# A change to a kernel

A Trainium2 kernel in Tile. Each change is traced through the code before it is run; then its result is given, and at the end why.

## The inputs

From the reference program:

~~~python
D_MODEL = 1024
BATCH = 1
SEQ = 256
DEPTH = 1
CHUNK = 64
Q_BLOCK = 128
MIX_WIDTH = D_MODEL
POOL_WIDTH = MIX_WIDTH // 2
POOL_WINDOWS = (2, 4, 8, 16)
POOL_GROUPS = len(POOL_WINDOWS)
POOL_GROUP_DIM = POOL_WIDTH // POOL_GROUPS
ATTN_WIDTH = MIX_WIDTH - POOL_WIDTH
DIFF_HEAD_DIM = 64
V_HEAD_DIM = 2 * DIFF_HEAD_DIM
N_DIFF_HEADS = ATTN_WIDTH // V_HEAD_DIM
IN_WIDTH = POOL_WIDTH + 3 * ATTN_WIDTH
D_FF = 2816
CONV_WIDTH = 3
ROPE_THETA = 10000.0
EPS = 1e-6
D_MIX = 2 * D_MODEL
SSD_WIDTH = D_MIX // 2
SSD_HEAD_DIM = 64
SSD_HEADS = SSD_WIDTH // SSD_HEAD_DIM
SSD_GROUPS = 2
SSD_STATE = 128
SSD_CONV = 4
SSD_XBC = SSD_WIDTH + 2 * SSD_GROUPS * SSD_STATE
ML_WIDTH = D_MIX - SSD_WIDTH
ML_HEADS = 8
ML_HEAD_DIM = ML_WIDTH // ML_HEADS
ML_CONV = 4
IN_COLS = (SSD_WIDTH + SSD_XBC + SSD_HEADS) + (4 * ML_WIDTH + 2 * ML_HEADS)
MOE_GROUPS = 4
EXPERTS_PER_GROUP = 8
N_EXPERTS = MOE_GROUPS * EXPERTS_PER_GROUP
TOP_K = 2
D_EXPERT = D_MODEL // 2
STAB_INIT = -1e30
def setup_inputs(seed=0):
    out = dict(first_inputs(seed))
    for name, value in second_inputs(seed + 1).items():
        if name != "x":
            out[name + "_2"] = value
    return out
def setup_inputs(seed=0):
    import zlib
    import numpy as np
    out = dict(_drawn_inputs(seed))
    spreads = {}
    factors = {'lambda_k2': 4.926,
     'conv_b': 2.695,
     'ml_conv_b_2': 3.43,
     'ml_i_bias_2': 64.0,
     'ml_norm_w_2': 12.517,
     'router_e_b_2': 24.151,
     'norm_f_w_2': 8.023,
     'lambda_q1': 3.803,
     'ssd_conv_b_2': 4.544,
     'ssd_norm_w_2': 4.34,
     'norm2_w_2': 3.085,
     'router_g_b_2': 5.183}
    for name, (base, spread) in spreads.items():
        noise = np.random.default_rng([zlib.crc32(name.encode()), seed]).standard_normal(out[name].shape)
        drawn = base * np.exp(spread * noise) if base else spread * noise
        out[name] = __import__('jax').numpy.asarray(drawn.astype(out[name].dtype))
    for name, factor in factors.items():
        out[name] = (out[name] * factor).astype(out[name].dtype)
    return out
~~~

## The kernel

This version passes the check below. Parts that the changes do not touch are left out, as marked.

~~~python
import contextlib
import math
from contextlib import ExitStack
import numpy as np
import concourse.bass as bass
import concourse.tile as tile
from concourse import mybir
F32 = mybir.dt.float32
F32R = mybir.dt.float32r
BF16 = mybir.dt.bfloat16
I32 = mybir.dt.int32
U32 = mybir.dt.uint32
# ... lines 13 to 15 left out
PSUM = bass.MemoryType.PSUM
# ... lines 17 to 20 left out
T = 256
D = 1024
KC = 8
NG = 22
LAG = 4
# ... lines 26 to 29 left out
NE = 32
CAP = 32
GR = 4
# ... lines 33 to 35 left out
HD_V = 12
# ... lines 37 to 76 left out
class Kern:
# ... lines 78 to 94 left out
    def prep_to(self, h, parts=1, between=None):
        nc = self.nc
        while self.prepped <= min(h, N_HALF - 1):
# ... lines 98 to 100 left out
            hi = self.hp.tile([128, 8, 128], F32R, tag=f"whi{i % 3}", name=f"whi{i}")
            lo = self.hp.tile([128, 8, 128], F32R, tag=f"wlo{i % 3}", name=f"wlo{i}")
# ... lines 103 to 118 left out
    def mm3(self, ps, w, j, x, start, stop):
        nc = self.nc
        hi, lo = w
        xh, xl = x
# ... lines 123 to 125 left out
    def gemm_tile(self, ps, i, xs, start=True, stop=True, first=0, between=None):
# ... lines 127 to 131 left out
    def gemm_late(self, ps, i, xs, after=None):
        hi, lo = self.weights(i, 1)
# ... lines 134 to 142 left out
        for _ in range(n):
# ... lines 144 to 150 left out
    def split(self, pool, tag, src, scale, hi_eng=None):
        nc = self.nc
        n = src.shape[-1]
        hi = pool.tile([128, n], F32R, tag=tag + "h", name=f"{tag}h{self.uid()}")
        lo = pool.tile([128, n], F32R, tag=tag + "l", name=f"{tag}l{self.uid()}")
# ... lines 156 to 158 left out
        else:
            nc.scalar.activation(hi, src, AF.Copy, scale=scale)
            nc.vector.scalar_tensor_tensor(
                lo, in0=src, scalar=scale, in1=hi.bitcast(F32), op0=ALU.mult, op1=ALU.subtract
# ... lines 163 to 203 left out
    def sq_add(self, acc, k, src, scale=None):
# ... lines 205 to 273 left out
        self.ident = self.idr.bitcast(F32)
# ... lines 275 to 315 left out
    def block1(self):
        nc, tc = self.nc, self.tc
        st = ExitStack()
        keep = st.enter_context(tc.tile_pool(name="keep", bufs=1))
        sa = ExitStack()
        bp = sa.enter_context(tc.tile_pool(name="b1", bufs=1))
        b2 = sa.enter_context(tc.tile_pool(name="b1d", bufs=2))
        pg = st.enter_context(tc.tile_pool(name="pg", bufs=2, space=PSUM))
        pt = st.enter_context(tc.tile_pool(name="pt", bufs=2, space=PSUM))
# ... lines 325 to 327 left out
        bp.tile([128, 24], F32, name="offb")
# ... lines 329 to 393 left out
        def scores(g, S):
            q, k = rot["q", g], rot["k", g]
            def step(qb, half):
                c0, L = (0, 128) if qb == 0 else (128, 256)
# ... lines 398 to 408 left out
        def softmax(g, S):
# ... lines 410 to 418 left out
            for r in range(4):
                for qb in range(2):
                    c0, L = (0, 128) if qb == 0 else (128, 256)
# ... lines 422 to 429 left out
            at = bp.tile([128, 2, 384], F32, tag="at", name=f"at{g}")
            for hh in range(2):
                for qb in range(2):
                    c0, L = (0, 128) if qb == 0 else (128, 256)
# ... lines 434 to 440 left out
        def turn(g, at):
            aT = []
            for hh in range(2):
                tp = pt.tile([128, 512], F32, tag="t", name=f"atp{g}{hh}")
                for b in range(3):
                    nc.tensor.transpose(tp[:, b * 128 : b * 128 + 128], at[:, hh, b * 128 : b * 128 + 128], self.ident)
                t = bp.tile([128, 3, 128], F32, name=f"aT{2 * g + hh}")
                nc.scalar.activation(t, tp[:, 0:384].rearrange("p (a b) -> p a b", a=3), AF.Copy)
                aT.append(t)
            return aT
# ... lines 451 to 503 left out
        S = psc.tile([128, 4, 512], F32, tag="S", name="S0")
# ... lines 505 to 508 left out
        S = psc.tile([128, 4, 512], F32, tag="S", name="S1")
# ... lines 510 to 513 left out
        for i in range(4):
            hi, lo = self.weights(HD_V + i)
            hi = hi.rearrange("p (a c) b -> p a (c b)", a=2)
            lo = lo.rearrange("p (a c) b -> p a (c b)", a=2)
            for u in range(2):
                kx = 2 * i + u
                for b in range(2):
                    sl = slice(b * 128, b * 128 + 128)
                    xh, xl = xg[kx][0][:, sl], xg[kx][1][:, sl]
# ... lines 523 to 562 left out
        def heads_out(hp, ot):
            tp = pt.tile([128, 2, T], F32, tag="t", name=f"otp{hp}")
# ... lines 565 to 607 left out
        bp = st.enter_context(tc.tile_pool(name="b1f", bufs=1))
        b2 = st.enter_context(tc.tile_pool(name="b1fd", bufs=2))
# ... lines 610 to 621 left out
        def conv(j):
# ... lines 623 to 636 left out
            sg = b2.tile([128, T], F32, tag="sg", name=f"sg{j}")
# ... lines 638 to 640 left out
            hi = bp.tile([128, T], F32R, tag="ah", name=f"ah{j}", bufs=LAG + 3)
            lo = bp.tile([128, T], F32R, tag="al", name=f"al{j}", bufs=LAG + 3)
# ... lines 643 to 696 left out
    def block2(self):
        nc, tc = self.nc, self.tc
        st = ExitStack()
        bp = st.enter_context(tc.tile_pool(name="b2", bufs=1))
        b2 = st.enter_context(tc.tile_pool(name="b2d", bufs=2))
        pg = st.enter_context(tc.tile_pool(name="pg2", bufs=2, space=PSUM))
        pt = st.enter_context(tc.tile_pool(name="pt2", bufs=2, space=PSUM))
        sm_ = ExitStack()
        pm = sm_.enter_context(tc.tile_pool(name="pm2", bufs=4, space=PSUM, side="right"))
        xh = self.xh2
# ... lines 707 to 741 left out
        def norms():
            for m in range(8):
                for i in range(2):
                    scale = self.c("g_fin", m) if i else 1.0
# ... lines 746 to 801 left out
        def v_step(ch, i):
# ... lines 803 to 805 left out
            hi, lo = self.weights(idx)
            idx += 1
            hi = hi.rearrange("p (a c) b -> p a (c b)", a=2)
            lo = lo.rearrange("p (a c) b -> p a (c b)", a=2)
# ... lines 810 to 817 left out
            if i == 3:
                for b in range(2):
                    nc.scalar.activation(
                        va[b][:, 4 * ch : 4 * ch + 4, 0:128], vps[b].rearrange("p (h d) -> p h d", h=4), AF.Copy,
                        scale=rt2[:, b : b + 1],
# ... lines 823 to 846 left out
        def gates1():
            tp = pt.tile([128, 512], F32, tag="t", name="dtT")
            for b in range(2):
                nc.tensor.transpose(tp[:, b * 32 : b * 32 + 32], dti[0:32, b * 128 : b * 128 + 128], self.ident[0:32, 0:32])
            for b in range(2):
                nc.vector.tensor_scalar(raw[:, b, :], tp[:, b * 32 : b * 32 + 32], rt2[:, b : b + 1], None, op0=ALU.mult)
            nc.vector.tensor_tensor(X[:, :, 0:16], raw[:, :, 0:16], self.c("dtb", 0, 16).unsqueeze(1).broadcast_to([128, 2, 16]), ALU.add)
            nc.vector.scalar_tensor_tensor(
                X[:, :, 16:24], in0=raw[:, :, 24:32], scalar=-1.0,
                in1=self.c("fb", 0, 8).unsqueeze(1).broadcast_to([128, 2, 8]), op0=ALU.mult, op1=ALU.subtract,
            )
            nc.vector.tensor_tensor(ig, raw[:, :, 16:24], self.c("ib", 0, 8).unsqueeze(1).broadcast_to([128, 2, 8]), ALU.add)
# ... lines 859 to 861 left out
            nc.scalar.activation(ye, Xa, AF.Exp, scale=-1.0)
# ... lines 863 to 877 left out
            nc.vector.scalar_tensor_tensor(
                V[:, :, 0:16], in0=spl[:, :, 0:16], scalar=-1.0, in1=an.unsqueeze(1).broadcast_to([128, 2, 16]),
# ... lines 880 to 882 left out
        def split_rows(p0, p1, src, scale):
            nc.scalar.activation(RH[p0:p1, :], src, AF.Copy, scale=scale)
            nc.vector.scalar_tensor_tensor(
                RL[p0:p1, :], in0=src, scalar=scale, in1=RH[p0:p1, :].bitcast(F32), op0=ALU.mult, op1=ALU.subtract
            )
        def gates2():
# ... lines 889 to 900 left out
            nc.vector.tensor_tensor(tmc, C[:, 2, 0:16], C[:, 0, 0:16], ALU.subtract)
            nc.vector.tensor_copy(F_[:, 0, :], C[:, 0, 16:24])
            nc.vector.tensor_tensor(F_[:, 1, :], C[:, 1, 16:24], C[:, 2, 16:24], ALU.add)
            nc.vector.tensor_tensor(e_s, ig, F_, ALU.subtract)
        cm_ = []
        def gates3():
            ep = pt.tile([128, 512], F32, tag="t", name="ep")
            for b in range(2):
                nc.tensor.matmul(
                    ep[32:40, b * 128 : b * 128 + 128], e_s[:, b, :], self.ident, start=True, stop=True, skip_group_check=True
                )
            er = b2.tile([128, T], F32, tag="pr", name="er")
            nc.vector.tensor_copy(er[32:40, :], ep[32:40, 0:T])
# ... lines 914 to 917 left out
        def gates4():
            cmp_ = pt.tile([128, 512], F32, tag="t", name="cmp")
            for b in range(2):
                nc.tensor.transpose(cmp_[:, b * 8 : b * 8 + 8], cm_[0][32:40, b * 128 : b * 128 + 128], self.ident[32:40, 32:40])
            nc.vector.tensor_tensor(mt, F_, cmp_[:, 0:16].rearrange("p (a b) -> p a b", a=2), ALU.add)
        def blocks(ps, lhs, rhs):
            for sb in range(2):
                o = slice(0, 256) if sb == 0 else slice(256, 384)
# ... lines 926 to 930 left out
        def states():
            for g in range(2):
# ... lines 933 to 935 left out
                nc.scalar.activation(t, ps[:, 0:384], AF.Copy)
                CB.append(t)
        xdt_ = bp.tile([128, 2, 16, 64], F32, tag="xdt", name="xdt")
        def steps(hf):
            for b in range(2):
                ps = pt.tile([128, 512], F32, tag="t", name=f"xt{b}{hf}")
                for j in range(4):
                    c = 4 * hf + j
                    nc.tensor.transpose(ps[:, j * 128 : j * 128 + 128], xbc[2 + c // 2][:, c % 2, b * 128 : b * 128 + 128], self.ident)
                nc.vector.tensor_tensor(
                    xdt_[:, b, 8 * hf : 8 * hf + 8, :], ps.rearrange("p (h d) -> p h d", h=8),
                    spl[:, b, 8 * hf : 8 * hf + 8].unsqueeze(2).broadcast_to([128, 8, 64]), ALU.mult,
# ... lines 948 to 980 left out
        def rows(ps, p0, p1, i):
            for h, r in enumerate((RH, RL)):
                nc.tensor.matmul(
                    ps[:, 0:T], self.idr[p0:p1, p0 + i : p0 + i + 1].broadcast_to([p1 - p0, 128]), r[p0:p1, :],
                    start=(h == 0), stop=(h == 1), skip_group_check=True,
                )
        def decay(name, ps0, s0, ps1, s1, off):
            ar = scratch("ar")
            for b, (p_, s_) in enumerate(((ps0, s0), (ps1, s1))):
# ... lines 990 to 997 left out
        def ssd_decay(j):
            Ws = []
            for u in range(2):
                h = 2 * j + u
                cb = pt.tile([128, 512], F32, tag="t", name=f"cbc{h}")
                rows(cb, 0, 16, h)
# ... lines 1004 to 1008 left out
        def ssd_pair(j, Ws):
            yp = pm.tile([128, 512], F32, tag="m", name=f"yp{j}")
            for b in range(2):
                for u in range(2):
                    h = 2 * j + u
                    o = slice(64 * u, 64 * u + 64)
                    r = slice(128 * b, 256)
# ... lines 1016 to 1023 left out
        def ml_weights(h):
            cb = pt.tile([128, 512], F32, tag="t", name=f"ncm{h}")
            rows(cb, 32, 40, h)
# ... lines 1027 to 1032 left out
        def ml_head(h, W):
# ... lines 1034 to 1037 left out
            nc.scalar.activation(num[:, :, h, 0:129], np_[:, :, 0:129], AF.Copy)
        gacc = [e5[:, 1536 + 256 * g : 1792 + 256 * g] for g in range(2)]
        Ws = ssd_decay(0)
        for i in range(4):
            ps = pg.tile([128, 2, T], F32, tag="g", name=f"z{i}")
            if i == 3:
                m = nc.scalar.activation(em, mt, AF.Exp, scale=-1.0)
                self.behind(m, self.silu)
            for s in range(2):
                j = 2 * i + s
                nxt = ssd_decay(j + 1) if j < 7 else ml_weights(0)
                self.gemm_tile(ps[:, s, :], idx, xh)
# ... lines 1050 to 1068 left out
        def head_norms(h0, n):
            hs = slice(h0, h0 + n)
# ... lines 1071 to 1086 left out
        def head_out(h):
            tp = pt.tile([128, 512], F32, tag="t", name=f"ht{h}")
            for b in range(2):
                nb = num[:, b, h, 0:128]
                nc.vector.tensor_scalar(nb, nb, mv[:, b, h, 0:1], rs[:, b, h : h + 1], op0=ALU.subtract, op1=ALU.mult)
                nc.tensor.transpose(tp[:, b * 128 : b * 128 + 128], nb, self.ident)
            pr = b2.tile([128, T], F32, tag="pr", name=f"pr{h}")
            nc.vector.scalar_tensor_tensor(pr, in0=so[h // 2][:, h % 2, :], scalar=1.0, in1=tp[:, 0:256], op0=ALU.add, op1=ALU.mult)
# ... lines 1095 to 1104 left out
        for i in range(4):
            ps = pg.tile([128, 2, T], F32, tag="g", name=f"o{i}")
            for s in range(2):
                h = 2 * i + s
                nxt = ml_weights(h + 1) if h < 7 else None
                self.gemm_tile(ps[:, s, :], idx, xh, between=None if nxt else lambda: ml_head(h, Ws))
# ... lines 1111 to 1114 left out
            oh = b2.tile([128, 2, T], F32, tag="u", name=f"oh{i}")
            nc.vector.tensor_tensor(oh, ps, rhb, ALU.mult)
            so.append(bp.tile([128, 2, T], F32, tag=f"xbc{2 + i}", name=f"so{i}"))
            nc.scalar.activation(so[i], oh, AF.Tanh)
# ... lines 1119 to 1135 left out
        pa = self.ctx.enter_context(tc.tile_pool(name="pacc", bufs=1, space=PSUM, side="right"))
        self.accb = [pa.tile([128, 2, T], F32, name=f"eacc{c}") for c in range(4)]
        acc = self.acc = [self.accb[c // 2][:, c % 2, :] for c in range(8)]
        idx = HD_WO2
        early = set()
        for m in range(8):
            res = []
            for r in RES[m]:
                ys = b2.tile([128, 2, T], F32R, tag="u", name=f"ysp{r}")
                nc.scalar.activation(ys[:, 0, :], x2[:, r, :], AF.Copy)
                nc.gpsimd.tensor_tensor(ys[:, 1, :], x2[:, r, :], ys[:, 0, :].bitcast(F32), ALU.subtract)
# ... lines 1147 to 1158 left out
        st.close()
        self.mix = mix
    def block3(self, st):
        nc, tc = self.nc, self.tc
        mix = self.mix
        mo = self.moe
        pt = st.enter_context(tc.tile_pool(name="pt3", bufs=2, space=PSUM))
        pr = st.enter_context(tc.tile_pool(name="pr3", bufs=1, space=PSUM))
        self.H = mo.tile([128, 2, D], F32, name="H")
        H = self.H.rearrange("p b (c two n) -> p b two c n", two=2, n=128)
# ... lines 1169 to 1175 left out
        def tail(p, xr, at=None):
# ... lines 1177 to 1179 left out
            at = p % 4 if at is None else at
            for b in range(2):
                bs = slice(b * 128, b * 128 + 128)
                nc.tensor.transpose(hp_[b][:, at * 128 : at * 128 + 128], xr[:, bs], self.ident)
            for b in range(2):
                bs = slice(b * 128, b * 128 + 128)
# ... lines 1186 to 1188 left out
        def part(i, p0, p1, at=None):
            n = p1 - p0
            cs = slice(p0 % 4, p0 % 4 + n)
            at = cs.start if at is None else at
            src = [hp_[b][:, 128 * at : 128 * (at + n)] for b in range(2)]
            for b in range(2):
                junk = self.rsm.tile([128, 512], F32, tag="x3s", name=f"x3s{i}{b}", bufs=1)
                nc.scalar.activation(junk[:, 0 : 128 * n], src[b], AF.Square, accum_out=ssq[:, b, i : i + 1])
            if i == 2:
                for b in range(2):
                    nc.scalar.activation(root[:, b : b + 1], ssq[:, b, 2:3], AF.Sqrt, scale=1.0 / D, bias=sa[:, b : b + 1])
                nc.vector.scalar_tensor_tensor(sn, in0=ssq[:, :, 2], scalar=-0.5 / D, in1=sn, op0=ALU.mult, op1=ALU.add)
            for b in range(2):
                nc.scalar.activation(H[:, b, p0 // 4, cs, :], src[b].rearrange("p (c n) -> p c n", n=128), AF.Copy)
# ... lines 1203 to 1210 left out
                part(1, 4, 7)
                nc.vector.tensor_tensor(sa, ssq[:, :, 0], ssq[:, :, 1], ALU.add)
                nc.vector.tensor_scalar(sa, sa, 1.0 / D, EPS, op0=ALU.mult, op1=ALU.add)
                nc.vector.tensor_scalar(sn, sa, -0.5, None, op0=ALU.mult)
        prev = None
        copies = []
        for p, m in enumerate(MO):
            self.gemm_tile(
                acc[m], HD_WO2 + 8 + p, mix, start=False, stop=False, first=8, between=prev and (lambda: between(*prev))
            )
            xr = self.rsm.tile([128, T], F32, tag="x3g", name=f"x3g{m}", bufs=3)
            copies.append(nc.scalar.activation(xr, acc[m], AF.Copy))
            prev = p, xr
        rp = self.ppy.tile([128, 512], F32, tag="py", name="rankp")
# ... lines 1225 to 1231 stand in the diff
        )
        self.rt3 = rt = mo.tile([128, 2], F32, name="rt3")
        self.rsqrt_root(rt, root, sn)
        sm = mo
        L = sm.tile([128, 2, 40], F32, name="L")
        for b in range(2):
            nc.vector.scalar_tensor_tensor(
                L[:, b, :], in0=rl[:, b, 0:40], scalar=rt[:, b : b + 1], in1=self.c("rb", 0, 40), op0=ALU.mult, op1=ALU.add
            )
        gm = sm.tile([128, 2, 8], F32, name="gm")
        gi = sm.tile([128, 2, 8], U32, name="gi")
        for b in range(2):
            nc.vector.max(gm[:, b, :], L[:, b, 0:8])
# ... lines 1245 to 1247 left out
        nc.vector.tensor_tensor(
            mk, self.iotau.unsqueeze(1).broadcast_to([128, 2, 4]), gi[:, :, 0:1].broadcast_to([128, 2, 4]), ALU.not_equal
        )
        me = sm.tile([128, 2, 32], F32, name="me")
        nc.vector.scalar_tensor_tensor(
            me.rearrange("p b (g e) -> p b g e", g=4), in0=mk.unsqueeze(3).broadcast_to([128, 2, 4, 8]), scalar=-BIG,
# ... lines 1254 to 1261 left out
        oh = sm.tile([128, 2, 2, 32], BF16, name="oh")
        nc.vector.tensor_tensor(
            oh.rearrange("p k b e -> p b k e"), self.eordu.unsqueeze(1).unsqueeze(1).broadcast_to([128, 2, 2, 32]),
            ti[:, :, 0:2].unsqueeze(3).broadcast_to([128, 2, 2, 32]), ALU.is_equal,
        )
        for k in range(2):
            nc.tensor.matmul(
                rp[:, 0:64], self.stri, oh[:, k].rearrange("p b e -> p (b e)"), start=(k == 0), stop=False, skip_group_check=True
            )
            nc.tensor.matmul(rp[:, 32:64], self.onesb, oh[:, k, 0, :], start=False, stop=(k == 1), skip_group_check=True)
# ... lines 1272 to 1275 left out
        nc.vector.tensor_tensor(A, oh[:, 0], oh[:, 1], ALU.add)
# ... lines 1277 to 1281 left out
        def ranks():
            o = nc.vector.scalar_tensor_tensor(rank, in0=self.place, scalar=1.0 - MARK, in1=A, op0=ALU.add, op1=ALU.mult)
            self.behind(o, self.mult)
        self.ranks, self.counts = ranks, counts
        self.cnt = mo.tile([1, 32], I32, name="cnt")
        self.masked = me
        self.routed = rt, L, gm, tv, oh
        self.fixed = {}
    def gates(self, after):
        nc, mo = self.nc, self.moe
        sm = mo
        rt, L, gm, tv, oh = self.routed
        gd = sm.tile([128, 2, 4], F32, name="gd")
        o = nc.vector.tensor_tensor(gd, L[:, :, 0:4], gm[:, :, 0:1].broadcast_to([128, 2, 4]), ALU.subtract)
        self.behind(o, after)
        ge = sm.tile([128, 2, 4], F32, name="ge")
        nc.scalar.activation(ge, gd, AF.Exp)
        pg_ = sm.tile([128, 2], F32, name="pgr")
        nc.vector.reduce_sum(pg_, ge, axis=AX.X)
        td = sm.tile([128, 2], F32, name="td")
        o = nc.vector.tensor_tensor(td, tv[:, :, 1], tv[:, :, 0], ALU.subtract)
        self.behind(o, after)
        te = sm.tile([128, 2], F32, name="te")
        nc.scalar.activation(te, td, AF.Exp)
        den = sm.tile([128, 2], F32, name="den")
        nc.vector.scalar_tensor_tensor(den, in0=te, scalar=1.0, in1=pg_, op0=ALU.add, op1=ALU.mult)
        gt = sm.tile([128, 2, 2], F32, name="gt")
        nc.vector.reciprocal(gt[:, 0, :], den)
        nc.vector.tensor_tensor(gt[:, 0, :], gt[:, 0, :], rt, ALU.mult)
        nc.vector.tensor_tensor(gt[:, 1, :], gt[:, 0, :], te, ALU.mult)
        gq = self.xh.rearrange("p c s -> p (c s)")[:, 0 : 2 * (NE + 1)].rearrange("p (b e) -> p b e", b=2)
        nc.gpsimd.tensor_copy(gq[:, :, NE], rt)
        for b in range(2):
            g = gq[:, b, 0:NE]
            nc.vector.tensor_scalar(g, oh[:, 0, b, :], gt[:, 0, b : b + 1], None, op0=ALU.mult)
            nc.vector.scalar_tensor_tensor(
                g, in0=oh[:, 1, b, :], scalar=gt[:, 1, b : b + 1], in1=g, op0=ALU.mult, op1=ALU.add
            )
        rT = self.pmi.tile([128, 512], F32, tag="mi", name="rT")
        gT = rT[:, T : 2 * T]
        for b in range(2):
            m = nc.tensor.transpose(rT[0:32, b * 128 : b * 128 + 128], self.rank[:, b, :], self.ident)
            self.behind(m, self.at)
        self.RT = mo.tile([32, T], F32R, name="RT")
        nc.scalar.activation(self.RT, rT[0:32, 0:T], AF.Copy)
        for b in range(2):
            nc.tensor.transpose(gT[0 : NE + 1, b * 128 : b * 128 + 128], gq[:, b, :], self.ident)
        self.split_gates(NE + 1, gT)
    def split_gates(self, n, src):
        nc, G = self.nc, self.GT
        nc.scalar.activation(G[0:n, :], src[0:n, 0:T], AF.Copy)
        nc.vector.tensor_tensor(G[64 : 64 + n, :], src[0:n, 0:T], G[0:n, :].bitcast(F32), ALU.subtract)
    def moe_consts(self):
        nc, mo = self.nc, self.moe
        self.rwg = self.c("rw", 0, 320).rearrange("p (c e) -> p c e", c=8)
        rwg = nc.gpsimd.tensor_tensor(
            self.rwg, self.rwg, self.c("g_n2", 0, 8).unsqueeze(2).broadcast_to([128, 8, 40]), ALU.mult
# ... lines 1339 to 1342 left out
        ir = self.ident[0 : 64 + NE + 1, :]
        nc.gpsimd.tensor_tensor(self.id2, ir[:, 0 : NE + 1], ir[:, 64 : 64 + NE + 1], ALU.add)
        it = self.rsm.tile([128, 2 * CAP], I32, name="iti")
        nc.gpsimd.iota(it, pattern=[[1, 2 * CAP]], base=0, channel_multiplier=0)
# ... lines 1347 to 1350 left out
        self.iota1 = mo.tile([128, 2 * CAP], F32, name="iota1")
        nc.gpsimd.tensor_scalar(self.iota1, it[:, 0 : 2 * CAP], 1.0, None, op0=ALU.add)
        self.iotam = mo.tile([128, CAP], F32, name="iotam")
        nc.gpsimd.tensor_scalar(self.iotam, it[:, 0:CAP], MARK, None, op0=ALU.add)
        ip = self.rsm.tile([128, 1], I32, name="ipi")
        nc.gpsimd.iota(ip, pattern=[[0, 1]], base=1, channel_multiplier=1)
        self.iotap = mo.tile([128, T // CAP], F32, name="iotap")
        nc.gpsimd.tensor_copy(self.iotap[:, 0:1], ip)
        for d in range(1, 128 // CAP):
            ps = self.iotap[CAP * d : CAP * d + CAP, 0:1]
            nc.gpsimd.tensor_scalar(ps, ps, -float(CAP * d), None, op0=ALU.add)
        for r in range(1, T // CAP):
            nc.gpsimd.tensor_scalar(self.iotap[:, r : r + 1], self.iotap[:, 0:1], float(CAP * r), None, op0=ALU.add)
# ... lines 1364 to 1377 left out
        nc.gpsimd.tensor_scalar(sf2, self.ident, MARK, None, op0=ALU.mult)
# ... lines 1379 to 1381 left out
    def eregs(self, q):
# ... lines 1383 to 1386 left out
        if q % 6 == 0 or q == NSLOT or self.ereg is None:
            cnt = nc.values_load(self.cnt[0:1, i : i + 1] if i < GR else self.ce[0:1, 0, i : i + 1], engines=[SP])
            eid = EORDER[i] if i < GR else nc.values_load(self.ce[0:1, 1, i : i + 1], engines=[SP])
            self.ereg = cnt, eid
        return self.ereg
    def eload(self, q, regs=None):
# ... lines 1393 to 1396 left out
        slot = self.eslots[q % NSLOT]
        if q < NSLOT:
            nc.sync.dma_start(slot, self.we[EORDER[i], c])
        else:
            cnt, eid = regs or self.eregs(q)
            src = self.we[eid, c] if i < GR else self.we[bass.ds(eid, 1), c].rearrange("o p n -> (o p) n")
            nc.sync.dma_start(slot, src, cond=cnt > 0, cond_hint=True)
    def compact(self):
        nc, mo = self.nc, self.moe
# ... lines 1406 to 1416 left out
        def sizes(after):
# ... lines 1418 to 1422 left out
            nc.vector.tensor_scalar(cc[:, 1:2], ne, 0.0, ec[:, 2:3], op0=ALU.is_equal, op1=ALU.mult)
        def places():
            nc.tensor.matmul(pp[0:NE, 1:2], self.stri[0:NE, 0:NE], ne, start=False, stop=True, skip_group_check=True)
            nc.vector.tensor_tensor(pos, pp[0:NE, 1:2], cc[:, 1:2], ALU.add)
            for h in range(2):
                nc.vector.tensor_scalar(
                    P2[64 * h : 64 * h + NE, :], self.iotam[0:NE, 0:NE], pos, None, op0=ALU.is_equal
# ... lines 1430 to 1434 left out
        def moved():
            pd = self.ppy.tile([128, 512], F32, tag="py", name="cmpd")
# ... lines 1437 to 1444 left out
            nc.scalar.activation(self.RT, pd[0:NE, 0:T], AF.Copy)
        def gates():
            pg = self.pmi.tile([128, 512], F32, tag="mi", name="cmpg")
            nc.tensor.matmul(pg[0:NE, 0:T], P2, gT[0 : 64 + NE, :], start=True, stop=True, skip_group_check=True)
            self.split_gates(NE, pg)
        return sizes, places, order, moved, gates
    def gtile(self, name, shape, dt):
        if name not in self.fixed:
            self.fixed[name] = self.ep.tile(shape, dt, name=name, bufs=1)
        return self.fixed[name]
    def gather(self, i0, n, r0, S, xs, sel):
        nc = self.nc
        u = self.uid()
        def select():
            rk = self.rank
            if r0:
                rk = self.gtile("rk", [128, 2, 1], F32)
                nc.vector.tensor_scalar(rk, self.rank[:, :, i0 : i0 + 1], -float(CAP * r0), None, op0=ALU.add)
            iota = self.iota1
            if first:
                rk, iota = self.place, self.iotam
            for b in range(2):
                rc = rk[:, b, 0:1] if r0 else rk[:, b, i0 : i0 + n]
                o = nc.vector.tensor_tensor(
                    sel[:, b], iota[:, 0:S].unsqueeze(1).broadcast_to([128, n, S]),
                    rc.unsqueeze(2).broadcast_to([128, n, S]), ALU.is_equal,
                )
# ... lines 1472 to 1478 stand in the diff
                    between()
                ch = slice((c0 + c) * 128, (c0 + c) * 128 + 128)
                for b in range(2):
                    m = nc.tensor.matmul(
                        ps[:, c * n * S : (c + 1) * n * S], self.H[:, b, ch], sel[:, b].rearrange("p k s -> p (k s)"),
                        start=(b == 0), stop=(b == 1), skip_group_check=True,
                    )
            src = ps[:, 0 : per * n * S].rearrange("p (c s) -> p c s", c=per)
            if c0 < 4 or not first:
                g = self.gn2[:, c0 : c0 + per].unsqueeze(2).broadcast_to([128, per, n * S])
                self.mult = nc.vector.tensor_tensor(xs[:, c0 : c0 + per, :], src, g, ALU.mult)
            else:
                for c in range(per):
                    nc.scalar.activation(xs[:, c0 + c, :], src[:, c, :], AF.Copy, scale=self.gn2[:, c0 + c : c0 + c + 1])
            return m
# ... lines 1494 to 1512 stand in the diff
        nc = self.nc
# ... lines 1514 to 1520 stand in the diff
            if hint:
# ... lines 1522 to 1563 stand in the diff
        nc.vector.tensor_scalar(self.st, bp[:, 0:T], self.iotap[:, r : r + 1], None, op0=ALU.is_equal)
        return m0, m1, m2
# ... lines 1566 to 1590 stand in the diff
        self.pmi = st.enter_context(tc.tile_pool(name="pmi", bufs=1, space=PSUM))
# ... lines 1592 to 1610 stand in the diff
        sizes(chosen)
        parts[1]()
        self.counts()
# ... lines 1614 to 1621 stand in the diff
            loads, vals = nc.values_load_multi_w_load_instructions(src, engines=list(engines))
            for ld in loads:
                for a in after:
                    self.behind(ld, a)
            return vals[0], loads
        cv = {}
        def loads(i, first, n):
            for q in range(6 * i + first, 6 * i + first + n):
                self.eload(NSLOT + q)
        def more(i, r, before=()):
# ... lines 1632 to 1644 stand in the diff
                        self.behind(m, b)
                more(i, r + 1)
        def refill(q0, regs):
# ... lines 1648 to 1658 stand in the diff
            if i == 0:
# ... lines 1660 to 1667 stand in the diff
            if i + 1 < NE:
                cv[i + 1], before = count(i + 1, marks)
            if i:
                loads(i - 1, 4, 2)
            q0 = NSLOT + 6 * i
            if i < GR:
                ahead = 4 if i else min(4, max(0, 6 * GR - q0))
                regs = [self.eregs(q) for q in range(q0, q0 + ahead)]
            with tc.If(cv[i] > CAP, label=f"over{i}_1") as c:
                more(i, 1, before)
                if i < GR:
                    refill(q0, regs)
            if i < GR:
                with c.Else():
# ... lines 1682 to 1686 left out
        def last(i):
            self.turn()
            m = self.down(i)
            root = nc.scalar.activation(self.warm[:, 0:1], self.warm[:, 1:2], AF.Sqrt)
            self.behind(root, m)
            self.factors(0, self.left)
            self.flush()
        def nest(i):
# ... lines 1695 to 1697 left out
            with tc.If(cv[i] > 0) as c:
# ... lines 1699 to 1702 left out
        for i in range(GR):
            body(i)
        nest(GR)
    def factors(self, h, after):
        nc = self.nc
        ps = self.pmi.tile([128, 512], F32, tag="mi", name=f"go{self.uid()}")
        for c in range(4):
            nc.tensor.matmul(
                ps[:, 128 * c : 128 * c + 128], self.go[:, 4 * h + c : 4 * h + c + 1].broadcast_to([128, 128]), self.ident,
                start=True, stop=True, skip_group_check=True,
            )
        g = self.H.rearrange("p b d -> p (b d)")[:, 512 * h : 512 * h + 512]
        o = nc.scalar.activation(g, ps, AF.Copy) if h else nc.vector.tensor_copy(g, ps)
        self.behind(o, after)
# ... lines 1717 to 1739 stand in the diff
        nc.vector.tensor_scalar(sn, sv, -0.5 / D, -0.5 * EPS, op0=ALU.mult, op1=ALU.add)
        self.rsqrt_root(rt, root, sn)
# ... lines 1742 to 1753 stand in the diff
    return v.reshape(-1, 128).T
def _rows(v):
    v = np.asarray(v).reshape(1, -1)
    return np.broadcast_to(v, (128, v.shape[1]))
def _mt(w, cols):
    k = w.shape[0] // 128
    return w[:, cols].reshape(k, 128, 128).transpose(1, 0, 2)
def dense_stream(w_in, w_o, w_up, w_down, w_in_2, w_out_2):
    halves = []
    for part in (512, 1024):
        for g in range(2):
            for t in range(2):
                cols = []
# ... lines 1767 to 1770 left out
    for m in range(4):
        halves.append(_mt(w_in, slice(m * 128, m * 128 + 128)))
# ... lines 1773 to 1782 left out
    for what, j in FFN:
        if what == "u":
            halves.append(_mt(w_up, slice(j * 128, j * 128 + 128)))
        elif what == "d":
# ... lines 1787 to 1791 left out
    halves.append(_mt(dt, slice(0, 128)))
    xb = [_mt(w_in_2, slice(1024 + m * 128, 1024 + m * 128 + 128)) for m in XBC]
    qk = [_mt(w_in_2, slice(2576 + m * 128, 2576 + m * 128 + 128)) for m in QKO]
# ... lines 1795 to 1800 left out
    for m in range(8):
        halves.append(_mt(w_in_2, slice(m * 128, m * 128 + 128)))
    for m in range(8):
        halves.append(_mt(w_in_2, slice(5648 + m * 128, 5648 + m * 128 + 128)))
    t = w_out_2.reshape(16, 128, 8, 128)
    for kh in range(2):
        for m in range(8) if kh == 0 else MO:
            halves.append(t[8 * kh : 8 * kh + 8, :, m, :].transpose(1, 0, 2))
# ... lines 1809 to 1812 left out
def const_pack(a):
# ... lines 1814 to 1817 left out
    ecol[:GR, 1] = 1.0
    ecol[:NE, 2] = MARK + NE - 1 - np.arange(NE)
    parts = {
# ... lines 1821 to 1843 left out
    cols = [np.asarray(parts[n], np.float32) for n in CONST_COLS]
# ... lines 1845 to 1854 left out
def emit(tc, xT, pos, cp, wd, we, out, dbg=None, stage=3, manual=False):
    with ExitStack() as ctx:
        if manual:
            ctx.enter_context(tc.manual_schedule())
        K = Kern(ctx, tc, xT, pos, cp, wd, we, out, dbg)
        K.NR = 6
        K.hst = hst = ExitStack()
        K.hp = hst.enter_context(tc.tile_pool(name="hp", bufs=1, side="right"))
        hst.enter_context(tc.tile_pool(name="off", bufs=1, side="right")).tile([128, 16], F32, name="off")
        K.xhp = hst.enter_context(tc.tile_pool(name="xhp", bufs=1, side="right"))
# ... lines 1865 to 1872 left out
        K.eslots = [K.early[i][:, 0:2048] for i in (4, 0, 1, 5, 2, 6, 3, 7, 8)]
# ... lines 1874 to 1876 left out
        K.mixp = mst.enter_context(tc.tile_pool(name="mixp", bufs=1))
# ... lines 1878 to 1880 left out
        K.moe = ctx.enter_context(tc.tile_pool(name="moe", bufs=1))
        K.rsm = hst.enter_context(tc.tile_pool(name="rsm", bufs=1, side="right"))
        r2 = ctx.enter_context(tc.tile_pool(name="ring2", bufs=1, reuse_waits="tile"))
        ring2 = [r2.tile([128, 2048], F32, name=f"ringb{i}") for i in range(R2)]
        K.eslots += [K.y.rearrange("p c t -> p (c t)")] + ring2 + [K.ring[s % K.NR] for s in range(N_DENSE - K.NR, N_DENSE)]
# ... lines 1886 to 1889 left out
        K.ppy = s4.enter_context(tc.tile_pool(name="ppy", bufs=1, space=PSUM))
# ... lines 1891 to 1893 left out
        if stage == 2:
            for c in range(4):
                tc.nc.vector.tensor_copy(K.y[:, 2 * c : 2 * c + 2, :], K.accb[c])
# ... lines 1897 to 1900 left out
        K.eslots += [ring3[i] for i in ORD3]
        for q in range(10 + R2, len(K.eslots)):
            K.eload(q)
        K.ep = ctx.enter_context(tc.tile_pool(name="ep", bufs=2, side="right"))
        K.small = ctx.enter_context(tc.tile_pool(name="small2", bufs=2, side="right"))
# ... lines 1906 to 1912 left out
NSLOT = 10 + R2 + 6 + R3
# ... lines 1914 to 1928 left out
~~~

## The check

Each version is built for the chip and then run in the instruction-level simulator with its race detector on. The run must end, and the outputs must be finite and agree with the reference within bounds. A version can fail by a data race, a semaphore race, a deadlock, NaN or inf, wrong values, a read of memory that it has not written, or a refusal by the build. The simulator fills memory that was never written with NaN and refuses most reads of bytes that still belong to an earlier tile. Tile gives a tile its slot at its first write; tiles of one tag take their slots in the order in which the code first writes them, while other ready work may be reordered; a deadlock over slots is found when the kernel is built.

## Change 1, to the kernel above

~~~diff
--- before.py
+++ after.py
@@ -1225,7 +1225,6 @@
         hp_[0], hp_[1] = rp[:, 256:384], rp[:, 384:512]
         tail(*prev, 0)
         part(2, 7, 8, 0)
-        self.sums = self.accb
         self.residual()
         self.busy(
             rp[:, 256:512].rearrange("p (a b) -> p a b", a=2), self.idr, self.idr.unsqueeze(1).broadcast_to([128, 2, 128]), BUSY
@@ -1472,7 +1471,7 @@
             return o
         first = i0 == 0 and r0 == 0
         def inputs(c0, per, between=None):
-            pool, tag = (self.pmi, "mi") if c0 == 0 else (self.pgu, "gu") if c0 < 4 else (self.ppy, "py")
+            pool, tag = (self.pmi, "mi") if c0 == 0 else (self.pgu, "gu") if first else (self.ppy, "py")
             ps = pool.tile([128, 512], F32, tag=tag, name=f"xsp{u}_{c0}")
             for c in range(per):
                 if c == per // 2 and between:
@@ -1494,19 +1493,19 @@
         cuts = ((0, 2), (2, 2), (4, 4)) if first else ((0, 4), (4, 4))
         return [select] + [lambda *between, c=c: inputs(*c, *between) for c in cuts]
     def residual(self):
-        for j in range(4):
+        self.sums = [[self.accb[2 * b + h].rearrange("p a t -> p (a t)") for h in range(2)] for b in range(2)]
+        for h in range(2):
             for b in range(2):
                 self.nc.tensor.matmul(
-                    self.sums[j][:, b, :], self.ident, self.H[:, b, 256 * j : 256 * j + 256],
-                    start=(b == 0), stop=False, skip_group_check=True,
+                    self.sums[b][h], self.ident, self.H[:, b, 512 * h : 512 * h + 512], start=True, stop=False, skip_group_check=True
                 )
     def flush(self):
-        for b in range(2):
-            for y in self.y:
-                for j in range(4):
-                    rows = slice(CAP * j, CAP * j + CAP)
+        for y in self.y:
+            for b in range(2):
+                for h in range(2):
+                    rows = slice(2 * CAP * h, 2 * CAP * h + 2 * CAP)
                     self.nc.tensor.matmul(
-                        self.sums[j][:, b, :], self.st[rows, b * 128 : b * 128 + 128], y[rows, :],
+                        self.sums[b][h], self.st[rows, b * 128 : b * 128 + 128], y[rows, :],
                         start=False, stop=False, skip_group_check=True,
                     )
     def enter(self, i, r, xs, steps={}, hint=None, prev=None):
@@ -1514,7 +1513,7 @@
         u = self.uid()
         w = [self.eslots[(6 * i + c) % NSLOT] for c in range(4)]
         gu = self.pgu.tile([128, 512], F32, tag="gu", name=f"gu{u}")
-        sg, col = self.sg, self.col
+        z, col = self.z, self.col
         first = i == 0 and r == 0
         m0 = nc.scalar.activation(self.warm[:, 0:1], self.warm[:, 1:2], AF.Exp if first else AF.Silu)
         def ahead(o, engine):
@@ -1522,42 +1521,44 @@
                 with self.tc.issue_after(o.ins):
                     self.tc.mark_branch_hint_location(*hint, engines=[engine])
         ahead(m0, ACT_)
-        for kc in range(8):
-            for j in range(4):
-                wt = w[2 * (kc // 4) + j // 2].rearrange("p (k n) -> p k n", k=4)
+        for kc in range(4):
+            for t in range(4):
                 m1 = nc.tensor.matmul(
-                    gu[32 * j : 32 * j + 32, 0:256], xs[:, kc, :], wt[:, kc % 4, 256 * (j % 2) : 256 * (j % 2) + 256],
-                    start=(kc == 0), stop=(kc == 7), skip_group_check=True,
+                    gu[32 * t : 32 * t + 32, :], xs[:, 4 * (t // 2) + kc, :], w[t][:, 512 * kc : 512 * kc + 512],
+                    start=(kc == 0), stop=(kc == 3), skip_group_check=True,
                 )
             if kc == 0:
                 ahead(m1, PE_)
-            if kc == (6 if first else 1):
-                if prev is not None:
-                    self.turn()
+            if kc == (3 if first else 0):
                 bp = self.pmi.tile([128, 512], F32, tag="mi", name=f"rbp{u}")
                 nc.tensor.matmul(
                     bp[:, 0:T], self.idr[0:NE, i : i + 1].broadcast_to([NE, 128]), self.RT, start=True, stop=True,
                     skip_group_check=True,
                 )
-                for e, n in ((i, 128), (NE, 64)):
+                for e, n in ((i, 64), (NE, 32)):
                     nc.tensor.matmul(
                         bp[0:n, T : 2 * T], self.id2[:, e : e + 1].broadcast_to([64 + NE + 1, n]), self.GT,
                         start=True, stop=True, skip_group_check=True,
                     )
-                nc.scalar.activation(sg, bp[:, T : 2 * T], AF.Copy)
+                if prev is not None:
+                    self.turn()
+                sg = z[:, 0:256]
+                nc.scalar.activation(sg, bp[0:64, T : 2 * T], AF.Copy)
                 m = nc.vector.scalar_tensor_tensor(
-                    sg, in0=bp[:, 0:T], scalar=self.iotap[:, r : r + 1], in1=sg, op0=ALU.is_equal, op1=ALU.mult,
+                    sg, in0=bp[0:64, 0:T], scalar=self.iotap[0:64, r : r + 1], in1=sg, op0=ALU.is_equal, op1=ALU.mult,
                     accum_out=col,
                 )
                 ahead(m, DVE_)
-                if prev is not None:
-                    self.down(prev)
+            if kc == 1 and prev is not None:
+                self.down(prev)
             if kc in steps:
                 self.at = m1
                 steps[kc]()
-        nc.scalar.activation(sg[64:128, :], gu[0:64, 0:256], AF.Silu, scale=col[0:64, :])
+        nc.scalar.activation(z, gu[64:128, :], AF.Copy)
+        nc.vector.tensor_tensor(z, gu[0:64, :], z, ALU.add)
+        nc.scalar.activation(gu[32:64, :], z[0:32, :], AF.Silu, scale=col[0:32, :])
         m2 = nc.vector.scalar_tensor_tensor(
-            sg[64:128, :], in0=gu[64:128, 0:256], scalar=col[64:128, :], in1=sg[64:128, :], op0=ALU.mult, op1=ALU.mult
+            z[32:64, :], in0=z[32:64, :], scalar=col[32:64, :], in1=gu[32:64, :], op0=ALU.mult, op1=ALU.mult
         )
         if prev is not None:
             self.flush()
@@ -1566,25 +1567,24 @@
     def turn(self):
         nc = self.nc
         self.py = self.ppy.tile([128, 512], F32, tag="py", name=f"py{self.uid()}")
-        tp = self.py[:, T : T + 128]
-        for b in range(2):
-            nc.tensor.transpose(
-                tp[:, b * 64 : b * 64 + 64], self.sg[64:128, b * 128 : b * 128 + 128], self.ident[64:128, 64:128]
-            )
-        nc.scalar.activation(self.hT.rearrange("p b s -> p (b s)"), tp, AF.Copy)
+        tp = self.py[:, 0:128]
+        for q in range(4):
+            nc.tensor.transpose(tp[:, 32 * q : 32 * q + 32], self.z[32:64, 128 * q : 128 * q + 128], self.ident[32:64, 32:64])
+        nc.scalar.activation(self.hT.rearrange("p q s -> p (q s)"), tp, AF.Copy)
     def down(self, i):
         nc = self.nc
         py = self.py
-        for q in range(4):
-            wt = self.eslots[(6 * i + 4 + q // 2) % NSLOT].rearrange("p (k n) -> p k n", k=2)
-            for j in range(4):
+        for q in range(2):
+            for t in range(4):
+                kh, h = t % 2, t // 2
+                wt = self.eslots[(6 * i + 4 + kh) % NSLOT].rearrange("p (k n) -> p k n", k=2)
                 nc.tensor.matmul(
-                    py[32 * j : 32 * j + 32, 0:256], self.hT[:, q % 2, 32 * (q // 2) : 32 * (q // 2) + 32],
-                    wt[:, q % 2, 256 * j : 256 * j + 256], start=(q == 0), stop=(q == 3), skip_group_check=True,
+                    py[32 * t : 32 * t + 32, :], self.hT[:, 2 * kh + q, :], wt[:, q, 512 * h : 512 * h + 512],
+                    start=(q == 0), stop=(q == 1), skip_group_check=True,
                 )
         hi, lo = self.y
-        m = nc.scalar.activation(hi, py[:, 0:256], AF.Copy)
-        self.left = nc.vector.tensor_tensor(lo, py[:, 0:256], hi.bitcast(F32), ALU.subtract)
+        m = nc.scalar.activation(hi, py, AF.Copy)
+        self.left = nc.vector.tensor_tensor(lo, py, hi.bitcast(F32), ALU.subtract)
         return m
     def experts(self, st):
         nc, tc = self.nc, self.tc
@@ -1592,19 +1592,20 @@
         self.pgu = st.enter_context(tc.tile_pool(name="pgu", bufs=2, space=PSUM))
         NS = NSLOT
         assert NS == len(self.eslots)
-        self.y = [self.ep.tile([128, 256], F32R, name=f"y{j}", bufs=1) for j in range(2)]
+        self.y = [self.ep.tile([128, 512], F32R, name=f"y{j}", bufs=1) for j in range(2)]
         self.st = self.ep.tile([128, T], F32R, name="oneh", bufs=1)
-        self.hT = self.ep.tile([128, 2, 64], F32, name="hT", bufs=1)
-        self.sg = self.ep.tile([128, 256], F32, name="esg", bufs=1)
-        self.col = self.ep.tile([128, 1], F32, name="col", bufs=1)
+        self.hT = self.ep.tile([128, 4, CAP], F32, name="hT", bufs=1)
+        self.z = self.ep.tile([64, 512], F32, name="ez", bufs=1)
+        self.col = self.ep.tile([64, 1], F32, name="col", bufs=1)
         xh = self.ep.tile([128, 8, 2 * CAP], F32, name="xh", bufs=1)
-        sel = self.ep.tile([128, 2, GR, CAP], F32, name="sel", bufs=1)
+        self.xh = xh
         selh = self.ep.tile([128, 2, 1, 2 * CAP], F32, name="selh", bufs=1)
+        sel = self.ep.tile([128, 2, 2, 2 * CAP], F32, name="sel", bufs=1)
         self.warm = self.ep.tile([1, 2], F32, name="warm", bufs=1)
         nc.gpsimd.memset(self.warm, 0.0)
         self.xs = self.ep.tile([128, 8, GR * CAP], F32, name="xs", bufs=1)
-        self.xh = xh
-        groups = [self.gather(GR * g, GR, 0, CAP, self.xs, sel) for g in range(NE // GR)]
+        groups = {0: self.gather(0, GR, 0, CAP, self.xs, sel.rearrange("p b k (h s) -> p b (k h) s", h=2))}
+        groups |= {i: self.gather(i, 2, 0, 2 * CAP, self.xs, sel) for i in range(GR, NE, 2)}
         sizes, places, order, moved, gates = self.compact()
         parts = groups[0]
         chosen = parts[0]()
@@ -1614,8 +1615,9 @@
         places()
         parts[2]()
         order()
+        parts[3]()
         routing = {
-            0: self.ranks, 1: lambda: self.gates(chosen), 3: parts[3],
+            0: self.ranks, 1: lambda: self.gates(chosen),
         }
         def count(i, after, engines=(PE_, ACT_, DVE_, SP)):
             src = self.cnt[0:1, i : i + 1] if i < GR else self.ce[0:1, 0, i : i + 1]
@@ -1632,13 +1634,17 @@
             if r * CAP >= T:
                 return
             with tc.If(cv[i] > CAP * r, label=f"over{i}_{r}") if r > 1 else contextlib.nullcontext():
-                if r % 2:
-                    for f in self.gather(i, 1, r, 2 * CAP, xh, selh):
-                        f()
-                s0 = CAP * ((r - 1) % 2)
                 n = CAP * (r + 1)
+                odd = r % 2 == (0 if i < GR else 1)
+                if r == 1 and odd:
+                    xs = self.xs[:, :, 2 * CAP * (i % 2) + CAP : 2 * CAP * (i % 2) + 2 * CAP]
+                else:
+                    if not odd:
+                        for f in self.gather(i, 1, r, 2 * CAP, xh, selh):
+                            f()
+                    xs = xh[:, :, CAP:] if odd else xh[:, :, 0:CAP]
                 marks = self.enter(
-                    i, r, xh[:, :, s0 : s0 + CAP], {}, (f"over{i}_{r + 1}", cv[i] > n) if n < T else None, i
+                    i, r, xs, {}, (f"over{i}_{r + 1}", cv[i] > n) if n < T else None, i
                 )
                 for m in marks:
                     for b in before:
@@ -1648,11 +1654,11 @@
             for q in range(4):
                 self.eload(q0 + q, regs[q] if q < len(regs) else None)
         def body(i):
-            g, k = divmod(i, GR)
-            if k == 0 and g:
-                for f in groups[g][1:]:
+            if i in groups and i:
+                for f in groups[i][1:]:
                     f()
-            xs = self.xs[:, :, CAP * k : CAP * k + CAP]
+            s0 = CAP * i if i < GR else 2 * CAP * (i % 2)
+            xs = self.xs[:, :, s0 : s0 + CAP]
             marks = self.enter(
                 i, 0, xs, {} if i else routing, (f"over{i}_1", cv[i] > CAP if i else "LikelyTaken"), i - 1 if i else None
             )
@@ -1660,8 +1666,8 @@
                 moved()
                 gates()
                 self.rank = self.rank2
-            if k == GR - 1 and i + 1 < NE:
-                groups[g + 1][0]()
+            elif i + 1 in groups:
+                groups[i + 1][0]()
             before = ()
             if i == 0:
                 cv[0], _ = count(0, ())
@@ -1717,23 +1723,21 @@
     def finish(self):
         nc = self.nc
         H = self.H.rearrange("p b d -> p (b d)")
-        junk = H[:, 1024:1280]
-        g = [H[:, 256 * j : 256 * j + 256] for j in range(4)]
+        junk = H[:, 1536:2048]
+        g = [H[:, 512 * h : 512 * h + 512] for h in range(2)]
         o = self.xs.rearrange("p (b c) s -> p b (c s)", b=2)
-        oh = [self.xh.rearrange("p c s -> p (c s)"), H[:, 1280:1792]]
-        ss = self.moe.tile([128, 2, 4], F32, name="ss4")
+        oh = [self.xh.rearrange("p c s -> p (c s)"), H[:, 1024:1536]]
+        ss = self.moe.tile([128, 2, 2], F32, name="ss4")
         sv = self.moe.tile([128, 2], F32, name="sv4")
         rt = self.moe.tile([128, 2], F32, name="rt4")
         root = self.moe.tile([128, 2], F32, name="root4")
         sn = self.moe.tile([128, 2], F32, name="sn4")
         eps = self.eps
-        for j in range(4):
-            for b in range(2):
-                nc.scalar.activation(junk, self.sums[j][:, b, :], AF.Square, accum_out=ss[:, b, j : j + 1])
-            if j < 2:
-                nc.vector.tensor_tensor(
-                    o[:, :, 256 * j : 256 * j + 256], self.sums[j], g[j].unsqueeze(1).broadcast_to([128, 2, 256]), ALU.mult
-                )
+        for h in range(2):
+            for b in range(2):
+                nc.scalar.activation(junk, self.sums[b][h], AF.Square, accum_out=ss[:, b, h : h + 1])
+                if h == 0:
+                    nc.vector.tensor_tensor(o[:, b, :], self.sums[b][0], g[0], ALU.mult)
         nc.vector.reduce_sum(sv, ss, axis=AX.X)
         rooted = nc.scalar.activation(root, sv, AF.Sqrt, scale=1.0 / D, bias=eps)
         self.factors(1, rooted)
@@ -1742,12 +1746,9 @@
         out = self.out_d.rearrange("(b p) f -> p b f", b=2)
         for b in range(2):
             r = rt[:, b : b + 1]
-            nc.scalar.activation(o[:, b, 0:512], o[:, b, 0:512], AF.Copy, scale=r)
-            nc.scalar.dma_start(out[:, b, 0:512], o[:, b, 0:512])
-            for j in range(2, 4):
-                nc.vector.scalar_tensor_tensor(
-                    oh[b][:, 256 * j - 512 : 256 * j - 256], in0=self.sums[j][:, b, :], scalar=r, in1=g[j], op0=ALU.mult, op1=ALU.mult
-                )
+            nc.scalar.activation(o[:, b, :], o[:, b, :], AF.Copy, scale=r)
+            nc.scalar.dma_start(out[:, b, 0:512], o[:, b, :])
+            nc.vector.scalar_tensor_tensor(oh[b], in0=self.sums[b][1], scalar=r, in1=g[1], op0=ALU.mult, op1=ALU.mult)
             nc.sync.dma_start(out[:, b, 512:1024], oh[b])
 def _fm(v):
     v = np.asarray(v).reshape(-1)
~~~

### Trace

1. Hunks in order.
- block3: `self.sums = self.accb` removed.
- `inputs`: pool choice becomes mi / gu (first) / py.
- `residual`, `flush`: `sums[b][h]` is the whole bank `accb[2b+h]`; 512-wide matmuls, 64-row contraction in `flush`.
- `enter`: `sg` replaced by `z` [64,512]; gate/up loop is 4 kc × 4 t, 512 columns; gate broadcast to 64 rows; `turn` moved later, `down` at kc 1; new add of K halves; Silu written into `gu[32:64]`.
- `turn`: four 32-wide transposes into `py[:, 0:128]`; `hT` [128,4,32].
- `down`: 2 q × 4 t, full bank; `y` [128,512].
- `experts`: new tile shapes, `groups` keyed by expert, `parts[3]()` called before `enter`.
- `more`, `body`: new `xs` slices.
- `finish`: halves of 512.

2. Residual and flush. Each `sums[b][h]` has its own bank and one `start=True` matmul, so no group clears another's bits. In `down`, t = 2h + kh, so py rows 0:32 and 32:64 are kh 0 and 1 of h = 0, rows 64:128 of h = 1. `st` compares against `iotap`, which repeats 1..32 every 32 partitions, so the 64-row contraction sums the two kh partials. Could two row tiles hit one bank? Rows 0:64 go to `accb[2b]`, rows 64:128 to `accb[2b+1]`; the Trainium skill, PSUM page, forbids only different row tiles in one bank at once, and each bank here sees one row range in `flush`.

3. Gate/up values. Old code: `w[2*(kc//4) + j//2]` viewed [4,512], with j 0,1 gate and j 2,3 up. So w[0], w[2] are gate for kc 0-3 and 4-7; w[1], w[3] are up. New t=0: xs chunk kc, w[0]; t=1: chunk kc, w[1]; t=2: chunk 4+kc, w[2]; t=3: w[3]. Rows: gate-low 0:32, up-low 32:64, gate-high 64:96, up-high 96:128. `z = gu[64:128]`, then `z = gu[0:64] + z` gives gate in 0:32, up in 32:64. The groups sit in separate quadrants, each opened at kc 0. Values agree.

4. `col`. `bp[0:64, T:2T]` gets gate e=i on 64 rows, then rows 0:32 are overwritten with row NE (rt). The second `start=True` clears bits only. `col[0:32]` is rt for the Silu scale; `col[32:64]` is gate·rt for the up half, as the old 64/64 split had it. Operand legality: the add has one PSUM and one SBUF input; the `m2` instruction has `z[32:64]`, `col[32:64]` in SBUF at partition 32 and one PSUM input; the Silu write to PSUM is fp32. All are within the rules.

5. `z` reuse. Does `sg = z[:, 0:256]` destroy the previous expert's activations before `turn` reads them? `self.turn()` is traced before `nc.scalar.activation(sg, ...)`, so Tile orders the write after the transposes. For expert 0, `z[:, 0:256]` is written at kc 3, the whole `z` next; every byte is written before its read.

6. `turn` and `down` share `py`. Transposes write `py[:, 0:128]`, the copy to `hT` reads them, and the `down` matmuls that overwrite those columns read `hT` and so follow the copy. `hT[:, 2kh+q, :]` is d_expert chunk 2kh+q, and slot 4+kh row q is the same chunk, matching the old `q//2`, `q%2`. All 128×512 of `py` is written before `hi`, `lo` read it.

7. Expert 0 order. Old: at kc 1 `self.gates(chosen)` ran, at kc 6 the `bp` block read `self.RT` and `self.GT`. New: kc 0 `ranks`, kc 1 `gates`, kc 3 the block. `self.RT` exists and is written by then. `parts[3]()` must precede kc 0 since t=2 reads chunk 4; it now does. `ranks` uses `self.mult`: with c0=4 and first, the ScalarE branch runs, leaving `self.mult` from parts[2], as before. `gates` writes `gq` in `self.xh`, still assigned before use.

8. PSUM slots. First cuts: (0,2) mi, (2,2) gu, (4,4) gu; widths 256, 256, 512. Tag gu has 2 slots: both gather tiles, then `gu` of `enter` waits for the (2,2) tile, released by its multiply. The (4,4) tile no longer uses py. Non-first cuts (0,4) mi, (4,4) py are unchanged in pool; with n=2, S=64, per·n·S = 512 fits one bank. py sequence per trip: `turn`'s tile, released after `down`; the gather's tile comes between `enter` calls. mi: `bp` is last read by the `self.st` write after `flush`. The `compact` bodies are partly left out. No cycle shows in the printed lines.

9. Gather indices. Group 0: `sel` viewed [128,2,4,32], `iotam[:, 0:32]`. Group 4: `iota1[:, 0:64]` against `rank[:, b, 4:6]`, `sel[:, b]` [128,2,64]; `xs[:, c0:c0+4, :]` is 128 wide, expert 4 at 0:64, expert 5 at 64:128. `body(3)`: 4 in groups, select after `self.rank = self.rank2` set at i=0. `body(4)`: inputs, s0=0. `body(5)`: s0=64, then select of group 6. `body(31)`: s0=64; 32 not in groups. `body(0)`: `elif` skipped, 1 is not a key anyway.

10. Overflow rounds. i<4: odd = r even. r=1 gathers ranks 33..96 into `xh`, uses 0:32; r=2 uses 32:64; r=7 gathers 225..288. i≥4: odd = r odd. r=1 uses `xs[..., 64(i%2)+32 : +64]`, ranks 33..64; r=2 gathers 65..128, uses 0:32; r=3 uses 32:64; r=7 uses the upper half of the r=6 gather, ranks 225..256, matching `iotap[:, 7]`. The early select of the next group overwrites `sel`, not `xs`, and `more` uses `selh`. A read at r=3 is nested inside the r=2 block that wrote it.

11. `finish`. `xs` [128,8,128] views as `o` [128,2,512]. H columns: g0 0:512, g1 512:1024, `oh[1]` 1024:1536, junk 1536:2048; disjoint. `factors(h)` writes g[h] at 512h. `ss` [128,2,2] is fully written. ScalarE and VectorE both read `sums[b][0]`, one tile, which Tile serialises by bank.

12. SBUF. `ep` growth per partition: `y` 2×1024 bytes, `z` 2048 against `sg` 1024; `hT` 512, `sel` 1024 unchanged. Net 3072 bytes. The total cannot be formed, since ring sizes are left out; the reuse of `xs`, `xh`, `H` suggests a tight budget.

13. Weighing. No value, order or slot fault follows from the printed lines. The open risks are the 3 KiB growth and row tile changes between `residual`/`flush` and neighbours. The riskiest new access is `nc.scalar.activation(sg, bp[0:64, T : 2 * T], AF.Copy)` over `z`, closed by `self.turn()` traced just before it. The version is expected to pass.

Verdict before the run: it passes the check (chance of passing: 72 in 100).

### Result

The version passed the check. It also gave the right result on a Trainium2 chip.

## Why change 1 passed

A near version failed with a data race:

~~~text
PsumBankConflict: PSUM bank conflict (core 0): PE WRITE(eacc2_6042) and the earlier PE WRITE(eacc2_6042) both use PSUM bank 6, partitions 0-31, and nothing orders them: the earlier instruction is PE instruction #4123 and engine PE is only synchronized with PE instructions through #4112. PSUM collision: two Tensor Engine matmuls from different row tiles (stationary operands at SBUF partitions 64 and 0, tiling mode 32x128) write the same PSUM bank quadrant (partitions 0-127 and 0-127) without ordering. The PE array runs different row tiles of one tiling mode concurrently; on trn2 this is NRT error 1004 (PSUM_COLLISION) at 4 or more fp32 columns per matmul and silently wrong sums at 1-2 columns [cut]
~~~

From that version to this one:

~~~diff
--- before.py
+++ after.py
@@ -1502,10 +1502,9 @@
     def flush(self):
         for y in self.y:
-            for s in range(2):
-                for t in range(4):
-                    rows = slice(CAP * t, CAP * t + CAP)
-                    b = (s + t // 2) % 2
+            for b in range(2):
+                for h in range(2):
+                    rows = slice(2 * CAP * h, 2 * CAP * h + 2 * CAP)
                     self.nc.tensor.matmul(
-                        self.sums[b][t % 2], self.st[rows, b * 128 : b * 128 + 128], y[rows, :],
+                        self.sums[b][h], self.st[rows, b * 128 : b * 128 + 128], y[rows, :],
                         start=False, stop=False, skip_group_check=True,
                     )
@@ -1578,7 +1577,8 @@
         for q in range(2):
             for t in range(4):
-                wt = self.eslots[(6 * i + 4 + t // 2) % NSLOT].rearrange("p (k n) -> p k n", k=2)
+                kh, h = t % 2, t // 2
+                wt = self.eslots[(6 * i + 4 + kh) % NSLOT].rearrange("p (k n) -> p k n", k=2)
                 nc.tensor.matmul(
-                    py[32 * t : 32 * t + 32, :], self.hT[:, 2 * (t // 2) + q, :], wt[:, q, 512 * (t % 2) : 512 * (t % 2) + 512],
+                    py[32 * t : 32 * t + 32, :], self.hT[:, 2 * kh + q, :], wt[:, q, 512 * h : 512 * h + 512],
                     start=(q == 0), stop=(q == 1), skip_group_check=True,
                 )
~~~

The easiest place to break was `flush`, where several matmuls accumulate into the four banks `self.sums[b][h]`. The rule comes from the Trainium skill, PSUM page: different row tiles cannot access one PSUM bank at the same time, and software must order them. The message states the same.

The near version used `rows = slice(CAP * t, CAP * t + CAP)` with target `self.sums[b][t % 2]`. So t = 0 and t = 2 (stationary partitions 0 and 64) both fed `sums[b][0]`, and t = 1 and t = 3 (32 and 96) both fed `sums[b][1]`. The message names `eacc2`, which is `accb[2]` = `sums[1][0]`, with stationary operands at partitions 64 and 0 in mode 32x128. In the near `flush`, with `b = (s + t // 2) % 2`, only t = 2 of s = 0 (partition 64) and t = 0 of s = 1 (partition 0) write that bank.

Here `rows = slice(2 * CAP * h, 2 * CAP * h + 2 * CAP)` ties rows 0:64 to `accb[0]` and `accb[2]`, and rows 64:128 to `accb[1]` and `accb[3]`. In `flush` each bank sees one row tile. This sums correctly because `kh, h = t % 2, t // 2` in `down` places both K partials of one column half in adjacent rows. The old `flush` was safe the same way: `sums[j]` received only rows `CAP * j`.

The trace in hindsight. Step 2 decided it: it asked whether two row tiles could hit one bank and closed the question with one row range per bank, the exact rule the near version broke. It also tied the 64-row contraction to t = 2h + kh in `down`. Step 8 rested partly on left-out `compact` bodies, step 12 on left-out ring sizes. The result settles both: the build found slots without a cycle and room for the 3072 extra bytes. Step 13's doubt about row tile changes around `residual` and `flush` raised no conflict, and the chip run was right. Step 13 ranked the write over `z` as riskiest; the near version shows the bank mapping in `flush` was a live hazard.

To carry over. When a change regroups matmuls with fewer than 128 contraction rows into PSUM accumulators, list for each bank the start partitions of the stationary operands that write it. More than one start partition per bank quadrant written, within one tiling mode and with only queue order between the matmuls, is a collision.
